# A change to a kernel

A Trainium2 kernel in raw Bass. Each change is traced through the code before it is run; then its result is given, and at the end why.

## The inputs

From the reference program:

~~~python
D_MODEL = 1024
BATCH = 1
SEQ = 512
DEPTH = 1
DEC_BATCH = 8
DEC_SEQ = 1
PAST_LEN = 4096
PAGE_SIZE = 128
N_HEADS_A = 4
DK_A = 128
DV_A = 256
MLSTM_CHUNK = 128
D_B = 1024
N_GROUPS_B = 4
DG_B = D_B // N_GROUPS_B
CHUNK_B = 128
D_FF = 2816
CONV_W = 3
EPS = 1e-6
P_IN = 2 * N_HEADS_A * DK_A + 2 * N_HEADS_A * DV_A + 2 * N_HEADS_A + 2 * D_B + 2 * D_MODEL
kernel_name = "hybrid_mlstm_gmlp_convffn_step"
_drawn_inputs = setup_inputs
def setup_inputs(seed: int = 0) -> dict:
    key = jax.random.key(seed)
    ks = jax.random.split(key, 24)
    nrm = jax.random.normal
    f32 = jnp.float32
    inp = {}
    inp['x_prompt'] = nrm(ks[0], (BATCH, SEQ, D_MODEL), f32)
    inp['x_sample'] = nrm(ks[1], (DEC_BATCH, DEC_SEQ, D_MODEL), f32)
    inp['state_mlstm_C'] = 0.5 * nrm(ks[2], (DEPTH, DEC_BATCH, N_HEADS_A, DV_A, DK_A), f32)
    inp['state_mlstm_n'] = 0.5 * nrm(ks[3], (DEPTH, DEC_BATCH, N_HEADS_A, DK_A), f32)
    inp['state_mlstm_m'] = nrm(ks[4], (DEPTH, DEC_BATCH, N_HEADS_A), f32)
    inp['state_ffn_conv'] = nrm(ks[5], (DEPTH, DEC_BATCH, CONV_W - 1, 2 * D_FF), f32)
    inp['w_in'] = nrm(ks[6], (DEPTH, D_MODEL, P_IN), f32) * D_MODEL ** -0.5
    inp['b_igate'] = -1.0 + 0.1 * nrm(ks[7], (DEPTH, N_HEADS_A), f32)
    inp['b_fgate'] = 3.0 + 0.1 * nrm(ks[8], (DEPTH, N_HEADS_A), f32)
    inp['g_norm1'] = 1.0 + 0.05 * nrm(ks[9], (DEPTH, D_MODEL), f32)
    inp['g_vnorm'] = 1.0 + 0.05 * nrm(ks[10], (DEPTH, D_B), f32)
    inp['w_spatial'] = 0.5 * nrm(ks[11], (DEPTH, N_GROUPS_B, CHUNK_B, CHUNK_B), f32) * CHUNK_B ** -0.5
    inp['b_spatial'] = 1.0 + 0.1 * nrm(ks[12], (DEPTH, N_GROUPS_B, CHUNK_B), f32)
    inp['w_branch_a'] = nrm(ks[13], (DEPTH, N_HEADS_A * DV_A, D_MODEL), f32) * (N_HEADS_A * DV_A) ** -0.5
    inp['w_branch_b'] = nrm(ks[14], (DEPTH, D_B, D_MODEL), f32) * D_B ** -0.5
    inp['w_out'] = nrm(ks[15], (DEPTH, D_MODEL, D_MODEL), f32) * D_MODEL ** -0.5
    inp['g_norm2'] = 1.0 + 0.05 * nrm(ks[16], (DEPTH, D_MODEL), f32)
    inp['w_up'] = nrm(ks[17], (DEPTH, D_MODEL, 2 * D_FF), f32) * D_MODEL ** -0.5
    inp['conv_w'] = nrm(ks[18], (DEPTH, CONV_W, 2 * D_FF), f32) * CONV_W ** -0.5
    inp['conv_b'] = 0.02 * nrm(ks[19], (DEPTH, 2 * D_FF), f32)
    inp['w_down'] = nrm(ks[20], (DEPTH, D_FF, D_MODEL), f32) * D_FF ** -0.5
    inp['g_final'] = 1.0 + 0.05 * nrm(ks[21], (D_MODEL,), f32)
    return inp
def setup_inputs(seed=0):
    import zlib
    import numpy as np
    out = dict(_drawn_inputs(seed))
    spreads = {}
    factors = {'conv_b': 4.364}
    for name, (base, spread) in spreads.items():
        noise = np.random.default_rng([zlib.crc32(name.encode()), seed]).standard_normal(out[name].shape)
        drawn = base * np.exp(spread * noise) if base else spread * noise
        out[name] = __import__('jax').numpy.asarray(drawn.astype(out[name].dtype))
    for name, factor in factors.items():
        out[name] = (out[name] * factor).astype(out[name].dtype)
    return out
~~~

## The kernel

This version passes the check below. Parts that the changes do not touch are left out, as marked.

~~~python
from contextlib import ExitStack
import concourse.bass as bass
from concourse import mybir
F32 = mybir.dt.float32
F32R = mybir.dt.float32r
ALU = mybir.AluOpType
ACT = mybir.ActivationFunctionType
AX_X = mybir.AxisListType.X
P = 128
D_MODEL, SEQ, NB = 1024, 512, 8
NH, DK, DV = 4, 128, 256
NG, D_FF, CONV_W = 4, 2816, 3
EPS = 1e-6
TOK = SEQ + NB
HALF = TOK // 2
KT = D_MODEL // P
NC = SEQ // P
FT = D_FF // P
# ... lines 19 to 31 left out
S_UP = S_WO + 8
S_DN = S_UP + 2 * FT
DN_CUTS = (0, 8, 15, 22)
N_SLOTS = S_DN + 3 * KT
PARTS = (slice(0, 280), slice(280, TOK))
Y_DVE = (5, 6)
CH = 120
XN_AT = ((), (), (), (), (0, 1), (2, 3), (4, 5), (6, 7))
WARM = 10
# ... lines 41 to 47 stand in the diff
B_VB, B_SP, B_K, B_V, B_UNIT = 0, 8, 16, 20, 28
ROWB = 2 * NH * DK
ROW = ROWB + 4 * NH
class At:
    def __init__(self, c, i=None, s=0):
        self.c, self.i, self.s = c, i, s
    def __call__(self, extra=0):
        return self.c + extra if self.i is None else self.i * self.s + (self.c + extra)
    def half(self, extra=0):
        return self.c // 2 + extra if self.i is None else self.i * (self.s // 2) + (self.c // 2 + extra)
    def plus(self, k):
        return At(self.c + k, self.i, self.s)
def hybrid_layer(nc, ins, outs):
    with ExitStack() as ctx:
# ... lines 62 to 64 left out
        assert fence is not None
        def at(name, shape, offset, dt=F32):
            return nc.alloc_sbuf_tensor_at(name, shape, dt, offset=base + offset)
        def sb(name, shape, dt=F32):
            return ctx.enter_context(nc.sbuf_tensor(name, shape, dt))
        def sem(name):
            return ctx.enter_context(nc.semaphore(name))
        XB = KT * TOK * 4
        xh = at("xh", [P, KT, TOK], 0, F32R)
# ... lines 74 to 80 stand in the diff
        xuh = at("xuh", [P, KT, TOK], 2 * XB, F32R)
        xul = at("xul", [P, KT, TOK], 3 * XB, F32R)
        rbc1 = at("rbc1", [P, TOK], 5 * XB + 12288)
        hbh = at("hbh", [P, KT, TOK], 2 * XB, F32R)
        hbl = at("hbl", [P, KT, TOK], 3 * XB, F32R)
        mh = at("mh", [P, KT, TOK], 2 * XB, F32R)
        ml = at("ml", [P, KT, TOK], 3 * XB, F32R)
        actl = at("actl", [P, FT, TOK], 2 * XB, F32R)
        g_tok = at("g_tok", [P, NC, D_MODEL], 4 * XB)
# ... lines 90 to 98 left out
        hal = at("hal", [P, KT, TOK], 5 * XB, F32R)
        so = at("so", [P, KT, TOK], 5 * XB)
        F0 = 79040
        cst = at("cst", [P, 2 * FT, 2, NB], F0)
        cwb = at("cwb", [P, 2 * FT, 4], F0 + 2816)
        sconv = at("sconv", [P, 2 * FT, NB], F0 + 3520)
        nconv = at("nconv", [P, 2 * FT, 2 + NB], F0 + 4928)
        up = [at(f"up{t}", [P, 2 + TOK], F0 + 6688 + 2112 * t) for t in range(2)]
        conv = [at(f"conv{t}", [P, TOK], F0 + 10912 + 2080 * t) for t in range(2)]
# ... lines 108 to 127 stand in the diff
        v_tok = at("v_tok", [P, NC, NH, DVA], Q0 + 16800)
        sd = at("sd", [P, NH, NC, P], Q0 + 33248)
        G0 = Q0 + 16512
# ... lines 131 to 147 left out
        acth = at("acth", [P, FT, TOK], Q0, F32R)
        R0 = 165952
        raw_pair = at("raw_pair", [P, 2, KT * P], R0)
        raw = [raw_pair[:, t, :] for t in range(2)]
        whi = [at(f"whi{t}", [P, KT * P], R0 + 8192 + (4096 + 32) * t, F32R) for t in range(2)]
        wlo = [at(f"wlo{t}", [P, KT * P], R0 + 16384 + 96 + (4096 + 64) * t, F32R) for t in range(2)]
# ... lines 154 to 200 left out
        acc = st("acc", [P, TOK], 0)
# ... lines 202 to 205 left out
        gains = sb("gains", [P, 4, KT])
# ... lines 207 to 228 left out
        out_ps = [ctx.enter_context(nc.psum_tensor(f"out{t}", [P, 2, 512], F32)) for t in range(2)]
# ... lines 230 to 232 left out
        def gate_cols(t, part=0):
# ... lines 234 to 251 left out
        class VPair(Pair):
            def __init__(self, v):
# ... lines 254 to 258 left out
                self.a, self.d = (out_ps[self.t0][:, r, 0:HALF] for r in range(2))
                self.b, self.c = (out_ps[self.t1][:, r, 0:HALF] for r in range(2))
                r0, r1 = raw[self.t0], raw[self.t1]
                self.a11, self.a12, self.a21, self.a22 = r0[:, 0:HW], r0[:, HW:], r1[:, 0:HW], r1[:, HW:]
                self.sums = vsum
                self.factor = (self.a11, self.a12, vsum[:, 3, :], vsum[:, 1, :], vsum[:, 0, :], vsum[:, 2, :], self.a22)
        class DownPair(Pair):
            def __init__(self, i):
# ... lines 267 to 280 stand in the diff
        pairs_w = [Pair(q) for q in range(GATE_PAIRS)]
        pairs_v = [VPair(v) for v in range(V_PAIRS)]
        def vb_slot(j):
            return At(S_FIRST + j if j < 2 else S_VB + j)
        def piece(q):
            return slice(W_CUTS[q] * P, W_CUTS[q + 1] * P)
# ... lines 287 to 313 left out
        w_loaded = [sem(f"w_loaded{t}") for t in range(2)]
        w_hi = sem("w_hi")
        w_lo = sem("w_lo")
        done = sem("slots_done")
        evac = [sem(f"bank_emptied{t}") for t in range(2)]
# ... lines 319 to 377 left out
        s_pd = sem("products_done")
# ... lines 379 to 383 left out
        s_dc = sem("down_product_copied")
        s_nh = sem("branch_half_hi")
        s_nl = sem("branch_half_lo")
# ... lines 387 to 399 left out
        s_ah = sem("hidden_hi")
        s_al = sem("hidden_lo")
        s_nc = sem("conv_rows_kept")
# ... lines 403 to 411 stand in the diff
        s_stdf = sem("final_std")
        s_rf = sem("final_scale")
        s_rp = sem("final_scale_in_psum")
# ... lines 415 to 418 left out
        s_out = sem("outputs_stored")
        s_yout = sem("y_stored")
        s_mp = sem("memory_prepared")
        def evacuated(eng, n):
            eng.wait_ge(evac[n.c % 2], n.half(2))
        block = ctx.enter_context(nc.Block())
        @block.sync
        def _(sp):
            def load(n, src, width=KT * P):
                p = n.c % 2
                if n.c >= 2:
                    sp.wait_ge(w_lo, n(-1))
                sp.dma_start(raw[p][:, 0:width], src).then_inc(w_loaded[p], 16)
# ... lines 432 to 443 left out
            sp.dma_start(gains[:, :, :], ins["gains"]).then_inc(s_g, 16)
# ... lines 445 to 448 left out
            for t in range(2):
                sp.dma_start(raw[t][:, piece(2)], wp[1 + t][:, piece(2)]).then_inc(w_loaded[t], 16)
# ... lines 451 to 456 left out
            for pr in pairs_v:
# ... lines 458 to 462 left out
                sp.dma_start(raw[pr.t0][:, :], wp[n2.c]).then_inc(w_loaded[pr.t0], 16)
# ... lines 464 to 466 left out
                sp.dma_start(raw[pr.t1][:, :], wp[n3.c]).then_inc(w_loaded[pr.t1], 16)
# ... lines 468 to 477 left out
            sp.dma_start(raw[pr.t1][:, :], wp[S_O + 1]).then_inc(w_loaded[pr.t1], 16)
# ... lines 479 to 485 left out
            sp.wait_ge(done, pr.n[1](2))
# ... lines 487 to 501 left out
            for pr in pairs_w:
# ... lines 503 to 506 left out
                sp.dma_start(raw[pr.t0][:, :], wp[n0.c + 1]).then_inc(w_loaded[pr.t0], 16)
                sp.wait_ge(s_pl, 7 * pr.v + 7)
                sp.dma_start(raw[pr.t1][:, :], wp[n0.c + 3]).then_inc(w_loaded[pr.t1], 16)
            load_slots(S_WO, S_DN)
# ... lines 511 to 519 stand in the diff
                load(pr.n[4], down_weights(pr.j, 0))
                load(pr.n[5], down_weights(pr.j + 1, 0))
                src, width = down_slot(pr.i + 1, 0)
                sp.wait_ge(s_sw, 4 * pr.v + 4)
                sp.wait_ge(s_pl, 7 * pr.v + 2)
                sp.dma_start(raw[pr.t0][:, 0:width], src).then_inc(w_loaded[pr.t0], 16)
# ... lines 526 to 532 stand in the diff
            sp.wait_ge(s_y, Y_DVE[0])
            store_y(0, 0, Y_DVE[0])
# ... lines 535 to 541 left out
        def _(act):
            def A(out, in_, func=ACT.Copy, **kw_):
                return act.activation(out, in_, func, **kw_)
            def split(n, width=KT * P):
                p = n.c % 2
                act.wait_ge(w_loaded[p], n.half(1) * 16)
                if n.c >= 2:
                    act.wait_ge(done, n())
                A(whi[p][:, 0:width], raw[p][:, 0:width]).then_inc(w_hi, 1)
            def ready(n):
                act.wait_ge(done, n(2))
            def apart():
                act.wait_ge(done, 1)
# ... lines 555 to 566 left out
            def first_hi(t, q):
                if q < 2:
                    act.wait_ge(s_fw[q], 16)
                else:
                    act.wait_ge(w_loaded[t], 16)
                A(whi[t][:, piece(q)], raw[t][:, piece(q)]).then_inc(s_fh if q < 2 else w_hi, 1)
            act.wait_ge(s_g, 16)
            for k in range(KT):
                act.wait_ge(s_x[k], 16)
                A(xuh[:, k, :], x0[:, k, :], scale=gains[:, 0, k:k + 1]).then_inc(s_xuh, 1)
# ... lines 577 to 579 left out
            for k in range(KT):
                if k == 4:
                    act.wait_ge(w_loaded[0], 32)
                    act.wait_ge(done, At(S_GATE)())
                    A(gate_cols(whi[0]), gate_cols(raw[0])).then_inc(w_hi, 1)
                    A(both(ftmp[0][:, :]), out2(At(S_FIRST))).then_inc(evac[0], 1)
                A(xsq[:, k, :], x0[:, k, :], ACT.Square).then_inc(s_sq, 1)
            split(At(S_VB + 2))
            ready(At(S_FIRST + 1))
            A(both(ftmp[1][:, :]), out2(At(S_FIRST + 1))).then_inc(evac[1], 1)
            act.wait_ge(s_ss1, 1)
            act.wait_ge(s_init, 1)
            A(both(rbc1[:, :]), aux[:, :, 0:HALF], ACT.Sqrt, bias=eps[:, :], scale=1.0 / D_MODEL).then_inc(s_std, 1)
# ... lines 593 to 799 left out
            def by_plain(i):
                n = At(S_BY + 2 * i)
                last = i == WHOLE - 1
# ... lines 803 to 819 left out
            def ay_pair(pr):
# ... lines 821 to 829 left out
                act.wait_ge(w_loaded[pr.t1], n1.half(1) * 16)
                factor_hi(pr, 6)
                act.wait_ge(w_loaded[pr.t0], n2.half(1) * 16)
                act.wait_ge(s_pd, 6 * pr.v + 5)
                A(whi[pr.t0][:, 0:HW], raw[pr.t0][:, 0:HW]).then_inc(s_nh, 1)
# ... lines 835 to 837 left out
                A(whi[pr.t0][:, HW:], raw[pr.t0][:, HW:]).then_inc(w_hi, 3)
# ... lines 839 to 841 left out
                last = pr is pairs_w[-1]
# ... lines 843 to 858 left out
            with act.Fori(0, KT // 2) as i:
                for t in range(2):
# ... lines 861 to 864 left out
                    A(x2h[:, i * 2 + t, :], x1[:, i * 2 + t, :], scale=gains[:, 2, bass.ds(i * 2 + t, 1)]).then_inc(s_x2h, 1)
            def up_step(i, first=False, last=False):
                for t in range(2):
# ... lines 868 to 877 left out
                    A(conv[t][:, 0:SEQ], up[t][:, 2:2 + SEQ], ACT.Identity, scale=cwb[:, f, 2:3], bias=cwb[:, f, 3:4])\
# ... lines 879 to 884 left out
                A(acth[:, i, :], silu[:, :]).then_inc(s_ah, 1)
            up_step(0, True)
# ... lines 887 to 897 stand in the diff
                A(sqa[:, :], x1[:, j, :], ACT.Square).then_inc(s_sqf, 1)
            def dn_gained(j):
                A(xg[:, j, :], x1[:, j, :], scale=gains[:, 3, j:j + 1])
# ... lines 901 to 903 left out
            def down_pair(pr):
                q, n = pr.q, pr.n
                act.wait_ge(w_loaded[pr.t0], n[4].half(1) * 16)
                act.wait_ge(done, n[4]())
# ... lines 908 to 910 left out
                act.wait_ge(done, n[5]())
                factor_hi(pr, 2)
                factor_hi(pr, 3)
# ... lines 914 to 919 stand in the diff
                act.wait_ge(s_pd, 6 * pr.v + 3)
                act.wait_ge(w_loaded[pr.t1], n[5].half(1) * 16)
                factor_hi(pr, 6)
                act.wait_ge(w_loaded[pr.t0], n[6].half(1) * 16)
                act.wait_ge(s_pd, 6 * pr.v + 5)
# ... lines 925 to 931 stand in the diff
            down_combination_hi(2, dtf[:, 2, :, :], 2)
            split(At(S_DN + 3), down_width(2))
            down_combination_hi(1, dtf[:, 1, :, :], 3)
# ... lines 935 to 961 stand in the diff
                A(xg[:, KT - 1, h], x1[:, KT - 1, h], scale=gains[:, 3, KT - 1:KT]).then_inc(s_xg, 1)
            def part_root(a):
                h = PARTS[a]
                act.wait_ge(s_ssf, a + 1)
# ... lines 966 to 974 stand in the diff
            part_gained(1)
            act.wait_ge(s_sp, 2)
            A(rbcf[:, PARTS[1]], scale_copy).then_inc(s_rf, 1)
            for j0, j1 in ((Y_DVE[1], KT - 1), (KT - 1, KT)):
                act.wait_ge(s_yp, KT - Y_DVE[0] + j1 - Y_DVE[1])
                act.dma_start(outs["y"][:, j0:j1, PARTS[1]], y[:, j0:j1, PARTS[1]]).then_inc(s_yout, 16)
        @block.vector
        def _(dve):
            TT, TS, STT = dve.tensor_tensor, dve.tensor_scalar, dve.scalar_tensor_tensor
            def low(n, width=KT * P):
                p = n.c % 2
                dve.wait_ge(w_hi, n(1))
                TT(wlo[p][:, 0:width], raw[p][:, 0:width], whi[p][:, 0:width].bitcast(F32), ALU.subtract)\
                    .then_inc(w_lo, 1)
            def ready(n):
                dve.wait_ge(done, n(2))
# ... lines 991 to 994 left out
            dve.memset(eps[:, :], EPS).then_inc(done, 1)
            dve.memset(mrun[:, :], 0.0).then_inc(s_init, 1)
            dve.memset(ones[:, :], 1.0).then_inc(evac[0], 1)
            dve.memset(nd[:, :, :], 0.0).then_inc(evac[1], 1)
            dve.memset(srt[:, :, :], 0.0).then_inc(tre[0], 1)
            dve.memset(dm[:, :, :, :], 0.0).then_inc(tre[1], 1)
            def first_low(t, q):
                if q < 2:
                    dve.wait_ge(s_fh, 2 * q + t + 1)
                else:
                    dve.wait_ge(w_hi, t + 1)
                TT(wlo[t][:, piece(q)], raw[t][:, piece(q)], whi[t][:, piece(q)].bitcast(F32), ALU.subtract)\
                    .then_inc(s_fl if q < 2 else w_lo, 1)
# ... lines 1008 to 1017 left out
            for k in range(2, KT):
                if k == 4:
                    dve.wait_ge(w_hi, At(S_GATE)(1))
                    TT(gate_cols(whi[0], 1), gate_cols(raw[0]), gate_cols(whi[0]).bitcast(F32), ALU.subtract)\
                        .then_inc(w_lo, 1)
# ... lines 1023 to 1071 left out
            def gate_outputs():
# ... lines 1073 to 1076 left out
                last = mmax[:, :].rearrange("h (c t) -> h c t", c=NC)[:, :, P - 1]
# ... lines 1078 to 1252 left out
            def v_pair(pr):
                (n0, n1, n2, n3), j = pr.n, pr.j
                last = slice(HALF - NB, HALF)
# ... lines 1256 to 1346 left out
            def x_sum(r, k0, h):
                cols = slice(h * HALF, (h + 1) * HALF)
                part = (slice(None), slice(k0, k0 + KT // 2), cols)
# ... lines 1350 to 1358 left out
            def unit_gated(u):
                dve.wait_ge(s_ht, u + 1)
                part = unit_part(u)
                TT(so[part], so[part], aux[:, 1, 0:DV].rearrange("p (a b) -> p a b", a=2), ALU.mult).then_inc(s_p, 1)
            def unit_low(u):
                dve.wait_ge(s_hah, u + 2)
                part = unit_part(u)
# ... lines 1366 to 1398 left out
            def by_plain(i):
                n = At(S_BY + 1 + 2 * i)
                last = i == WHOLE - 1
# ... lines 1402 to 1430 left out
            def ay_pair(pr):
# ... lines 1432 to 1453 left out
                last = pr is pairs_w[-1]
# ... lines 1455 to 1484 left out
            def wo_step(i):
                for t in range(2):
# ... lines 1487 to 1489 left out
                    TT(both(x1[:, j, :]), out2(n), both(xres[:, j, :]), ALU.add).then_inc(evac[n.c % 2], 1)
# ... lines 1491 to 1501 left out
            def hidden_low(i):
                dve.wait_ge(s_ah, i + 1)
                TT(actl[:, i, :], silu[:, :], acth[:, i, :].bitcast(F32), ALU.subtract).then_inc(s_al, 1)
            def quarter_sum(out, k0, h):
                part = (slice(None), slice(k0, k0 + KT // 2), slice(h * HALF, (h + 1) * HALF))
                TT(out, acth[part].bitcast(F32), actl[part].bitcast(F32), ALU.add)
            def up_step(i, first=False, last=False, extra=None):
                for t in range(2):
# ... lines 1510 to 1521 left out
                    if not first:
                        dve.wait_ge(s_nc, i * 2 + (t - 1))
                    TT(both(up[t][:, 2:2 + TOK]), out2(n), both(rbc2[:, :]), ALU.mult).then_inc(evac[n.c % 2], 1)
# ... lines 1525 to 1541 left out
            with dve.Fori(1, FT - 4) as i:
                up_step(i)
            def first_difference():
                TT(act00[:, :, :], act01[:, :, :], act00[:, :, :], ALU.subtract).then_inc(s_bt, 1)
            up_step(FT - 4, extra=lambda: quarter_sum(act00[:, :, :], 0, 0))
            up_step(FT - 3, extra=lambda: quarter_sum(act01[:, :, :], 0, 1))
# ... lines 1548 to 1557 stand in the diff
            def result():
                dve.drain()
                dve.nop().then_inc(s_x2f, 1)
            def dn_squares(j):
                dve.wait_ge(s_sqf, j + 1)
                TT(acc[:, :], acc[:, :], sqa[:, :], ALU.add).then_inc(s_accf, 1)
                dve.drain()
# ... lines 1565 to 1567 left out
            def down_weight_sums(pr):
                for n in pr.n[4:6]:
                    dve.wait_ge(w_loaded[n.c % 2], n.half(1) * 16)
                TT(dsum[:, 0, :], pr.a21, pr.a22, ALU.add).then_inc(s_sw, 1)
                dve.drain()
                TT(dsum[:, 1, :], dsum[:, 0, :], pr.a11, ALU.subtract).then_inc(s_sw, 1)
# ... lines 1574 to 1579 stand in the diff
                factor_low(pr, 0)
                factor_low(pr, 1)
                down_weight_sums(pr)
                factor_low(pr, 2)
# ... lines 1584 to 1589 stand in the diff
                dve.wait_ge(s_dc, pr.i + 1)
                dve.drain()
                TT(part(0, 0), part(0, 0), dtmp[:, 1, :], ALU.add)
# ... lines 1593 to 1595 left out
                TT(wlo[pr.t0][:, 0:HW], raw[pr.t0][:, 0:HW], whi[pr.t0][:, 0:HW].bitcast(F32), ALU.subtract).then_inc(s_nl, 1)
# ... lines 1597 to 1599 left out
                dve.wait_ge(w_hi, n[6](1))
                TT(wlo[pr.t0][:, HW:pr.next_width], raw[pr.t0][:, HW:pr.next_width],
                   whi[pr.t0][:, HW:pr.next_width].bitcast(F32), ALU.subtract).then_inc(w_lo, 3)
                dve.wait_ge(s_pd, 6 * pr.v + 6)
# ... lines 1604 to 1620 stand in the diff
            dve.drain()
            TT(dtf[:, 2, :, :], dtf[:, 1, :, :], act00[:, :, :], ALU.subtract).then_inc(s_bt, 1)
# ... lines 1623 to 1625 left out
            low(At(S_DN + 3), down_width(2))
            down_combination_low(0, act00[:, :, :], 1)
            down_combination_low(2, dtf[:, 2, :, :], 2)
            down_combination_low(1, dtf[:, 1, :, :], 3)
            down_combination_low(3, dtf[:, 3, :, :], 4)
# ... lines 1631 to 1672 stand in the diff
            part_y(1)
        @block.gpsimd
        def _(pool):
# ... lines 1676 to 1685 left out
            pool.wait_ge(done, At(S_VB + 2)(2))
# ... lines 1687 to 1696 left out
            def squares(jt, t):
                pool.wait_ge(tre[t], jt.half(2))
# ... lines 1699 to 1722 left out
            pool.dma_start(outs["v_sample"], gvs[:, :, :]).then_inc(s_out, 16)
            pool.wait_ge(s_gcd, 1)
            pool.memset(v_tok[:, :, :, DV:DVA], 1.0)
            pool.dma_start(outs["m_prompt"], mrun[:, NC:NC + 1]).then_inc(s_out, 16)
# ... lines 1727 to 1741 left out
            pool.dma_start(outs["m_sample"], srt[:, 3, :]).then_inc(s_out, 16)
# ... lines 1743 to 1769 left out
            pool.dma_start(outs["state"], state[:, :, :]).then_inc(s_out, 16)
            pool.wait_ge(done, pairs_w[-1].n[1](2))
            pool.dma_start(xres[:, 0:2, :], ins["x_all"][:, 0:2, :]).then_inc(s_xres, 16)
            pool.wait_ge(done, pairs_w[-1].n[3](2))
            pool.dma_start(xres[:, 2:KT, :], ins["x_all"][:, 2:KT, :]).then_inc(s_xrest, 16)
            pool.wait_ge(done, S_WO + 1)
# ... lines 1776 to 1778 left out
            pool.dma_start(outs["conv_old"], cst[:, :, 1, :]).then_inc(s_out, 16)
# ... lines 1780 to 1788 left out
            for j in range(KT):
# ... lines 1790 to 1792 left out
                pool.tensor_tensor(acc[:, :], acc[:, :], sqa[:, :], ALU.add)
                pool.drain()
            pool.nop().then_inc(s_acc, 1)
            with pool.Fori(0, FT) as i:
                for t in range(2):
                    pool.wait_ge(s_up, i * 2 + (t + 1))
                    pool.tensor_copy(nconv[:, i * 2 + t, :], up[t][:, SEQ:2 + TOK]).then_inc(s_nc, 1)
            pool.wait_ge(s_nc, 2 * FT)
            pool.dma_start(outs["conv_new"], nconv[:, :, :]).then_inc(s_out, 16)
# ... lines 1802 to 1808 stand in the diff
            pool.wait_ge(s_out, 16 * 6)
        @block.tensor
        def _(pe):
            def MM(*a, **k):
                return pe.matmul(*a, **k)
            def tile(n, hi, lo, k0=0, nk=KT, bank=None, use=None, start=True, stop=True, mid=None, mid_at=3, each=None, end=None, mids=None, halves=None):
                p = n.c % 2
                if halves is None:
                    pe.wait_ge(w_lo, n(1))
                else:
                    pe.wait_ge(s_nl, halves)
                if start:
                    pe.wait_ge(evac[p if bank is None else bank], n.half(1) if use is None else use)
                o = out_ps[p if bank is None else bank]
                for k in range(nk):
                    if each is not None:
                        pe.wait_ge(each, k + 1)
                    if halves is not None and k == KT // 2:
                        pe.wait_ge(w_lo, n(1))
# ... lines 1828 to 1837 left out
                m.then_inc(done, 1)
                if end is not None:
                    end()
            def transposes(b, evn, vb=None):
# ... lines 1842 to 1845 left out
                pe.wait_ge(tre[b.c % 2], b.half(1))
# ... lines 1847 to 1856 left out
            pe.wait_ge(evac[0], 1)
            for _ in range(WARM):
                MM(aux[:, 0, 0:P], ones[:, :], ones[:, :], start=True, stop=True)
            def first_pair():
                def part(t, k, wt, x):
                    for a in range(2):
                        m = MM(out_ps[t][:, a, 0:HALF], wt[:, k * P:(k + 1) * P], x[:, k, a * HALF:(a + 1) * HALF],
                               start=k == 0 and wt is whi[t] and x is xuh, stop=k == KT - 1 and wt is wlo[t])
                    return m
                def piece_ready(t, k, first, rest):
                    if k in (0, 2):
                        pe.wait_ge(first, k + t + 1)
# ... lines 1869 to 1955 left out
            def product(pr, f, o, x_hi, x_lo, first=True):
                pe.wait_ge(s_pl, 7 * pr.v + f + 1)
                wh, wl = pr.place(whi, f), pr.place(wlo, f)
                for k in range(KT // 2):
                    w = slice(k * P, (k + 1) * P)
                    MM(o, wh[:, w], x_hi[:, k, :], start=first and k == 0, stop=False)
                    MM(o, wh[:, w], x_lo[:, k, :], start=False, stop=False)
                    m = MM(o, wl[:, w], x_hi[:, k, :], start=False, stop=k == KT // 2 - 1)
                return m
            def x_quarter(k, h):
                part = (slice(None), slice(k * KT // 2, (k + 1) * KT // 2), slice(h * HALF, (h + 1) * HALF))
# ... lines 1967 to 2036 left out
            def branch_tile(pr, hi, lo):
# ... lines 2038 to 2040 left out
                for k in range(KT):
                    if k == KT // 2:
                        pe.wait_ge(w_lo, n(1))
# ... lines 2044 to 2048 left out
                m.then_inc(done, 1)
# ... lines 2050 to 2061 left out
            def norm_sums(ready, count, signal):
                pe.wait_ge(ready, count)
# ... lines 2064 to 2073 left out
            def down_quarter(k, h):
                part = (slice(None), slice(k * KT // 2, (k + 1) * KT // 2), down_cols(h))
                return acth[part], actl[part]
            def down_combination(r):
                return dth[:, r, :, :], dtl[:, r, :, :]
            def down_slot(n, bank, g, start, stop, halves=None, hidden=False):
                p = n.c % 2
                if halves is None:
                    pe.wait_ge(w_lo, n(1))
                else:
                    pe.wait_ge(s_nl, halves)
                for k in range(DN_CUTS[g], DN_CUTS[g + 1]):
                    r = k - DN_CUTS[g]
                    if halves is not None and r == KT // 2:
                        pe.wait_ge(w_lo, n(1))
                    if hidden and r == 0:
                        pe.wait_ge(s_al, FT - 1)
                    if hidden and k == FT - 1:
                        pe.wait_ge(s_al, FT)
                    w = slice(r * P, (r + 1) * P)
                    for wt, x in ((whi[p], acth), (whi[p], actl), (wlo[p], acth)):
                        for h in range(2):
                            m = MM(out_ps[bank][:, h, 0:HALF], wt[:, w], x[:, k, down_cols(h)],
                                   start=start and r == 0 and wt is whi[p] and x is acth,
                                   stop=h in stop and k == DN_CUTS[g + 1] - 1 and wt is wlo[p])
                m.then_inc(done, 1)
# ... lines 2100 to 2160 stand in the diff
            pe.wait_ge(s_dg, 1)
            for spread in (aux[:, 1, 0:2 * CH], scale_copy):
                for c in range(2):
                    m = MM(spread[:, c * CH:(c + 1) * CH], nd[0:CH, 1, c:c + 1].broadcast_to([CH, P]), ident[0:CH, 0:CH],
                           start=True, stop=True)
                m.then_inc(s_sp, 1)
_OUTS = {
    "y": (P, KT, TOK), "state": (P, NH, DVA), "m_prompt": (NH, 1), "conv_new": (P, 2 * FT, 2 + NB),
# ... lines 2169 to 2171 left out
def kernel(**inputs):
# ... lines 2173 to 2177 left out
    def slot(w, c):
        return w[:, c:c + P].reshape(KT, P, P).transpose(1, 0, 2).reshape(P, KT * P)
# ... lines 2180 to 2185 left out
    slots = [gates]
# ... lines 2187 to 2235 left out
~~~

## The check

Each version is built for the chip and then run in the instruction-level simulator with its race detector on. The run must end, and the outputs must be finite and agree with the reference within bounds. A version can fail by a data race, a semaphore race, a deadlock, NaN or inf, wrong values, a read of memory that it has not written, or a refusal by the build. The simulator fills memory that was never written with NaN and refuses most reads of bytes that still belong to an earlier tile.

## Change 1, to the kernel above

~~~diff
--- before.py
+++ after.py
@@ -41,7 +41,7 @@
 GW = 64
 W_CUTS = (0, 2, 4, 8)
 WHOLE = NC + 2
-DOWN_PAIRS = 3
+DOWN_PAIRS = KT // 2
 GATE_PAIRS = KT - WHOLE // 2
 HW = KT * P // 2
 V_PAIRS = 2
@@ -74,7 +74,6 @@
         xl = at("xl", [P, KT, TOK], XB, F32R)
         x2h = at("x2h", [P, KT, TOK], 0, F32R)
         x2l = at("x2l", [P, KT, TOK], XB, F32R)
-        xg = at("xg", [P, KT, TOK], 0)
         xsum = at("xsum", [P, TOK], 0)
         xsq = at("xsq", [P, KT, TOK], XB)
         y = at("y", [P, KT, TOK], XB)
@@ -108,20 +107,23 @@
         silu = at("silu", [P, TOK], F0 + 15072)
         rbc2 = at("rbc2", [P, TOK], F0 + 17152)
         sct = at("sct", [P, 2 * FT, NB], F0 + 6688)
-        LAST = (DN_CUTS[3] - DN_CUTS[2]) * P
         dth = at("dth", [P, 4, KT // 2, HALF], 0, F32R)
         dtl = at("dtl", [P, 4, KT // 2, HALF], XB, F32R)
         dtf = at("dtf", [P, 4, KT // 2, HALF], XB)
         dsum = at("dsum", [P, 4, HW], F0 + 6688)
         dtmp = at("dtmp", [P, 2, HALF], F0 + 14880)
-        whi_last = at("whi_last", [P, LAST], F0 + 6688, F32R)
-        wlo_last = at("wlo_last", [P, LAST], F0 + 6688 + 4096, F32R)
+        LAST = (DN_CUTS[3] - DN_CUTS[2]) * P
+        raw_last = [at("raw_last0", [P, LAST], 7 * XB + FT * TOK * 4), at("raw_last1", [P, LAST], F0)]
+        whi_last = [at(f"whi_last{t}", [P, LAST], 2 * LAST * 4 * t, F32R) for t in range(2)]
+        wlo_last = [at(f"wlo_last{t}", [P, LAST], 2 * LAST * 4 * t + LAST * 4, F32R) for t in range(2)]
+        sq6 = at("sq6", [P, TOK], F0 + 6688)
         assert F0 + 19232 <= 6 * XB
         M0 = 6 * XB
         x0 = at("x0", [P, KT, TOK], M0)
         c_ring = at("c_ring", [P, 4, KT, DK], M0)
         merged = at("merged", [P, KT, TOK], M0)
         x1 = at("x1", [P, KT, TOK], M0)
+        xg = x1
         Q0 = 7 * XB
         qT = at("qT", [P, NH, TOK], Q0)
         k_tok = at("k_tok", [P, NC, NH, DK], Q0 + 8320)
@@ -267,14 +269,17 @@
                 self.q = GATE_PAIRS + i
                 self.v = V_PAIRS + self.q
                 self.i, self.j = i, 2 * i
-                self.n = [At(S_DN + 6 * i + t) for t in range(8)]
+                self.last = i == DOWN_PAIRS - 1
+                self.early = i < DOWN_PAIRS - 2
+                self.n = [At(S_DN + 6 * i + t - 2 * max(i + 3 - DOWN_PAIRS, 0)) for t in range(8)]
                 self.t0, self.t1 = self.n[4].c % 2, self.n[5].c % 2
                 self.p1, self.p6 = (trp[t][:, :, :].rearrange("p a b -> p (a b)")[:, 0:HALF] for t in range(2))
                 self.p5, self.p7 = (aux[:, t, 0:HALF] for t in range(2))
                 r0, r1 = raw[self.t0], raw[self.t1]
                 self.a11, self.a12, self.a21, self.a22 = r0[:, 0:HW], r0[:, HW:], r1[:, 0:HW], r1[:, HW:]
                 self.factor = (self.a11, self.a12, dsum[:, 3, :], dsum[:, 1, :], dsum[:, 0, :], dsum[:, 2, :], self.a22)
-                self.next_width = down_width(0 if i == DOWN_PAIRS - 1 else 1)
+                self.next_width = down_width(1)
+                self.p4 = out_ps[(S_DN + 1) % 2][:, 0, 0:HALF] if self.early else self.p1
         def down_width(g):
             return (DN_CUTS[g + 1] - DN_CUTS[g]) * P
         pairs_d = [DownPair(i) for i in range(DOWN_PAIRS)]
@@ -403,9 +408,8 @@
         s_x2f = sem("result_ready")
         s_sqf = sem("result_squared")
         s_xg = sem("results_gained")
-        s_wh = sem("last_slot_hi")
-        s_wl = sem("last_slot_lo")
         s_half = sem("last_halves_done")
+        s_rl = sem("last_weights_loaded")
         s_sqs = sem("first_half_squares_summed")
         s_accf = sem("final_sums")
         s_ssf = sem("final_broadcast")
@@ -511,9 +515,8 @@
             def down_weights(j, g):
                 return ins["w_dn"][j, :, DN_CUTS[g] * P:DN_CUTS[g + 1] * P]
             def down_slot(i, s):
-                if i < DOWN_PAIRS:
-                    return down_weights(2 * i + s // 2, 1 + s % 2), down_width(1 + s % 2)
-                return down_weights(2 * i + s // 3, s % 3), down_width(s % 3)
+                j = 2 * i + s // 2 if i < DOWN_PAIRS - 1 else 2 * i - 1
+                return down_weights(j, 1 + s % 2), down_width(1 + s % 2)
             for s in range(4):
                 load(At(S_DN + s), *down_slot(0, s))
             for pr in pairs_d:
@@ -526,7 +529,12 @@
                 src, width = down_slot(pr.i + 1, 1)
                 sp.wait_ge(s_pl, 7 * pr.v + 7)
                 sp.dma_start(raw[pr.t1][:, 0:width], src).then_inc(w_loaded[pr.t1], 16)
-                for s in range(2, 4 if pr.i + 1 < DOWN_PAIRS else 6):
+                if pr.i == DOWN_PAIRS - 2:
+                    sp.wait_ge(s_al, FT)
+                    sp.wait_ge(s_out, 16 * 6)
+                    for t in range(2):
+                        sp.dma_start(raw_last[t][:, :], down_weights(KT - 1, 1 + t)).then_inc(s_rl, 16)
+                for s in range(2, 4 if pr.i + 3 < DOWN_PAIRS else 2):
                     load(At(S_DN + 6 * (pr.i + 1) + s), *down_slot(pr.i + 1, s))
             def store_y(a, j0, j1):
                 sp.dma_start(outs["y"][:, j0:j1, PARTS[a]], y[:, j0:j1, PARTS[a]]).then_inc(s_yout, 16)
@@ -887,11 +895,6 @@
             with act.Fori(1, FT - 1) as i:
                 up_step(i)
             up_step(FT - 1, last=True)
-            def split_last():
-                n = At(N_SLOTS - 1)
-                act.wait_ge(w_loaded[n.c % 2], n.half(1) * 16)
-                act.wait_ge(s_nc, 2 * FT)
-                A(whi_last[:, :], raw[n.c % 2][:, 0:LAST]).then_inc(s_wh, 1)
             def dn_square(j):
                 act.wait_ge(s_x2f, j + 1)
                 act.wait_ge(s_accf, j + 1)
@@ -914,6 +917,10 @@
                 act.wait_ge(s_pd, 6 * pr.v + 1)
                 factor_hi(pr, 4)
                 A(dtmp[:, 1, :], pr.p1).then_inc(s_dc, 1)
+                if pr.i > 0:
+                    dn_gained(pr.j - 2)
+                    if not pr.last:
+                        dn_gained(pr.j - 1)
                 act.wait_ge(s_pd, 6 * pr.v + 2)
                 act.wait_ge(s_sw, 4 * pr.v + 4)
                 factor_hi(pr, 5)
@@ -925,7 +932,7 @@
                 A(whi[pr.t0][:, 0:HW], raw[pr.t0][:, 0:HW]).then_inc(s_nh, 1)
                 act.wait_ge(s_pd, 6 * pr.v + 6)
                 A(whi[pr.t0][:, HW:pr.next_width], raw[pr.t0][:, HW:pr.next_width]).then_inc(w_hi, 3)
-                split(n[7], down_width(1 if pr is pairs_d[-1] else 2))
+                split(n[7], down_width(2))
             split(At(S_DN + 2), down_width(1))
             act.wait_ge(done, S_DN + 1)
             down_combination_hi(0, act00[:, :, :], 1)
@@ -935,27 +942,30 @@
             down_combination_hi(3, dtf[:, 3, :, :], 4)
             down_pair(pairs_d[0])
             for pr in pairs_d[1:]:
-                split(pr.n[2], down_width(1))
+                if pr.early:
+                    split(pr.n[2], down_width(1))
                 dn_square(pr.j - 2)
-                split(pr.n[3], down_width(2))
-                dn_square(pr.j - 1)
+                if pr.early:
+                    split(pr.n[3], down_width(2))
+                if not pr.last:
+                    dn_square(pr.j - 1)
                 down_pair(pr)
-            split(At(S_DN + 20), down_width(2))
-            dn_square(4)
-            split(At(S_DN + 21), down_width(0))
+            act.wait_ge(s_rl, 32)
+            for t in range(2):
+                A(whi_last[t][:, :], raw_last[t][:, :]).then_inc(w_hi, 1)
             dn_square(5)
-            split(At(S_DN + 22), down_width(1))
-            split_last()
-            for j in range(KT - 2):
-                dn_gained(j)
-            dn_square(6)
-            dn_gained(6)
+            dn_gained(5)
             table_of_sqrt()
             act.nop().then_inc(s_xg, 1)
-            act.wait_ge(s_accf, KT)
+            def sixth_square(a):
+                h = PARTS[a]
+                act.wait_ge(s_x2f, 2 * a + KT - 1)
+                A(sq6[:, h], x1[:, KT - 2, h], ACT.Square).then_inc(s_sqf, 1)
+                A(xg[:, KT - 2, h], x1[:, KT - 2, h], scale=gains[:, 3, KT - 2:KT - 1])
             def part_square(a):
                 h = PARTS[a]
-                act.wait_ge(s_x2f, KT + a)
+                act.wait_ge(s_x2f, 2 * a + KT)
+                act.wait_ge(s_accf, KT - 1)
                 A(sqa[:, h], x1[:, KT - 1, h], ACT.Square).then_inc(s_sqf, 1)
             def part_gained(a):
                 h = PARTS[a]
@@ -966,9 +976,11 @@
                 A(rbcf[:, h], aux[:, a, 0:h.stop - h.start], ACT.Sqrt, bias=eps[:, :], scale=1.0 / D_MODEL).then_inc(s_stdf, 1)
                 act.wait_ge(s_rf, a + 1)
                 A(aux[:, a, 0:h.stop - h.start], rbcf[:, h]).then_inc(s_rp, 1)
+            sixth_square(0)
             part_square(0)
             part_gained(0)
             part_root(0)
+            sixth_square(1)
             part_square(1)
             act.wait_ge(s_ssf, 2)
             A(nd[0:CH, 0, 0:2], out_ps[S_DN % 2][0:CH, :, 0], ACT.Sqrt, bias=eps[0:CH, :], scale=1.0 / D_MODEL).then_inc(s_stdf, 1)
@@ -1548,10 +1560,6 @@
             up_step(FT - 2, extra=lambda: quarter_sum(act10[:, :, :], KT // 2, 0))
             up_step(FT - 1, last=True, extra=first_difference)
             hidden_low(FT - 1)
-            def low_last():
-                dve.wait_ge(s_wh, 1)
-                TT(wlo_last[:, :], raw[(N_SLOTS - 1) % 2][:, 0:LAST], whi_last[:, :].bitcast(F32), ALU.subtract)\
-                    .then_inc(s_wl, 1)
             def dn_sum(j):
                 bank = (S_DN + j) % 2
                 return TT(both(x1[:, j, :]), out_ps[bank][:, :, 0:HALF], both(x1[:, j, :]), ALU.add).then_inc(evac[bank], 1)
@@ -1574,6 +1582,9 @@
                 dve.drain()
                 TT(dsum[:, 3, :], pr.a12, dsum[:, 1, :], ALU.subtract).then_inc(s_sw, 1)
                 TT(dsum[:, 2, :], pr.a11, pr.a21, ALU.subtract).then_inc(s_sw, 1)
+            def last_low(t):
+                dve.wait_ge(w_hi, At(N_SLOTS - 2 + t)(1))
+                TT(wlo_last[t][:, :], raw_last[t][:, :], whi_last[t][:, :].bitcast(F32), ALU.subtract).then_inc(w_lo, 1)
             def down_pair(pr):
                 q, n, j = pr.q, pr.n, pr.j
                 part = lambda t, h: x1[:, j + t, h * HALF:(h + 1) * HALF]
@@ -1584,6 +1595,10 @@
                 factor_low(pr, 3)
                 factor_low(pr, 4)
                 factor_low(pr, 5)
+                if pr.last:
+                    ready(n[3])
+                    dn_sum(j - 1)
+                    result()
                 dve.wait_ge(s_pd, 6 * pr.v + 3)
                 dn_sum(j)
                 factor_low(pr, 6)
@@ -1604,17 +1619,24 @@
                 dve.drain()
                 TT(dtmp[:, 0, :], dtmp[:, 0, :], pr.p7, ALU.add)
                 TT(part(0, 1), part(0, 1), dtmp[:, 1, :], ALU.add)
-                result()
-                low(n[7], down_width(1 if pr is pairs_d[-1] else 2))
+                if not pr.last:
+                    result()
+                low(n[7], down_width(2))
                 ready(n[5])
-                dn_sum(j + 1)
+                if pr.last:
+                    last_low(0)
+                if pr.early:
+                    dn_sum(j + 1)
+                else:
+                    TT(part(1, 0), part(1, 0), pr.p4, ALU.add)
                 dve.drain()
                 TT(part(1, 0), part(1, 0), dtmp[:, 0, :], ALU.add)
                 dve.drain()
                 TT(dtmp[:, 0, :], dtmp[:, 0, :], pr.p5, ALU.add).then_inc(s_dr, 1)
                 dve.drain()
                 TT(part(1, 1), part(1, 1), dtmp[:, 0, :], ALU.add)
-                result()
+                if pr.early:
+                    result()
             dve.wait_ge(s_nc, 2 * FT)
             quarter_sum(dtf[:, 1, :, :], KT // 2, 1)
             low(At(S_DN + 2), down_width(1))
@@ -1631,42 +1653,44 @@
             dve.memset(acc[:, :], 0.0).then_inc(s_accf, 1)
             down_pair(pairs_d[0])
             for pr in pairs_d[1:]:
-                low(pr.n[2], down_width(1))
+                if pr.early:
+                    low(pr.n[2], down_width(1))
                 dn_squares(pr.j - 2)
-                low(pr.n[3], down_width(2))
-                dn_squares(pr.j - 1)
+                if pr.early:
+                    low(pr.n[3], down_width(2))
+                if not pr.last:
+                    dn_squares(pr.j - 1)
                 down_pair(pr)
-            low(At(S_DN + 20), down_width(2))
-            dn_squares(4)
-            low(At(S_DN + 21), down_width(0))
+            last_low(1)
             dn_squares(5)
-            low(At(S_DN + 22), down_width(1))
-            low_last()
-            ready(At(S_DN + 20))
-            dn_sum(6)
-            result()
-            dn_squares(6)
-            def part_result(a):
-                h = PARTS[a]
-                dve.wait_ge(s_half, a + 1)
-                TT(x1[:, KT - 1, h], out_ps[(S_DN + 1) % 2][:, a, 0:h.stop - h.start], x1[:, KT - 1, h], ALU.add)\
-                    .then_inc(s_x2f, 1)
+            def part_result(t, a):
+                h, j = PARTS[a], KT - 2 + t
+                dve.wait_ge(s_half, 2 * a + t + 1)
+                TT(x1[:, j, h], out_ps[(S_DN + t) % 2][:, a, 0:h.stop - h.start], x1[:, j, h], ALU.add).then_inc(s_x2f, 1)
+            def sixth_squares(a):
+                dve.wait_ge(s_sqf, 2 * a + KT - 1)
+                TT(acc[:, PARTS[a]], acc[:, PARTS[a]], sq6[:, PARTS[a]], ALU.add).then_inc(s_accf, 1)
+                dve.drain()
             def part_scale(a):
                 h = PARTS[a]
                 dve.wait_ge(s_stdf, a + 1)
                 dve.reciprocal(rbcf[:, h], rbcf[:, h]).then_inc(s_rf, 1)
-                dve.wait_ge(s_xg, 1)
-                dve.wait_ge(s_rp, a + 1)
             def part_y(a):
                 h = PARTS[a]
                 for j in range(Y_DVE[a]):
                     TT(y[:, j, h], xg[:, j, h], aux[:, a, 0:h.stop - h.start], ALU.mult).then_inc(s_y, 1)
-            part_result(0)
+            part_result(0, 0)
+            sixth_squares(0)
+            part_result(1, 0)
             dve.wait_ge(s_sqf, KT)
             TT(sqa[:, PARTS[0]], sqa[:, PARTS[0]], acc[:, PARTS[0]], ALU.add).then_inc(s_sqs, 1)
             part_scale(0)
+            part_result(0, 1)
+            dve.wait_ge(s_xg, 1)
+            dve.wait_ge(s_rp, 1)
             part_y(0)
-            part_result(1)
+            sixth_squares(1)
+            part_result(1, 1)
             dve.wait_ge(s_stdf, 2)
             dve.reciprocal(nd[0:CH, 1, 0:2], nd[0:CH, 0, 0:2]).then_inc(s_dg, 1)
             dve.wait_ge(s_sp, 1)
@@ -1802,7 +1826,7 @@
             for a, h in enumerate(PARTS):
                 pool.wait_ge(s_rf, a + 1)
                 for j in range(Y_DVE[a], KT):
-                    pool.wait_ge(s_xg, 1 if j < KT - 1 else a + 2)
+                    pool.wait_ge(s_xg, 1 if j < KT - 2 else a + 2)
                     pool.tensor_tensor(y[:, j, h], xg[:, j, h], rbcf[:, h], ALU.mult).then_inc(s_yp, 1)
             for t in range(4):
                 pool.wait_ge(s_cs[t], 32)
@@ -2100,61 +2124,69 @@
             def down_pair(pr):
                 n, q = pr.n, pr.q
                 banks = [(S_DN + t) % 2 for t in range(2)]
-                for s in range(4):
-                    t, g = s // 2, 1 + s % 2
+                slots = n[0:4] if pr.early else n[2:4]
+                for s, m in enumerate(slots):
+                    t, g = 1 if pr.last else s // 2, 1 + s % 2
+                    stop = ((0, 1) if pr.last else (1,) if s == 3 else ()) if g == 2 else ()
                     if g == 1:
-                        pe.wait_ge(evac[banks[t]], At(S_DN + pr.j + t).half(1))
-                    down_slot(n[s], banks[t], g, g == 1, (1,) if s == 3 else (), pr.v if pr.i > 0 and s == 0 else None, pr.i == 0 and t == 0)
+                        pe.wait_ge(evac[banks[t]], At(S_DN + pr.j + t - (2 if pr.last else 0)).half(1))
+                    down_slot(m, banks[t], g, g == 1, stop, q if pr.i > 0 and s == 0 else None, pr.i == 0 and t == 0)
+                if pr.last:
+                    pe.wait_ge(evac[banks[0]], At(S_DN + pr.j).half(1))
                 if pr.i > 0:
                     pe.wait_ge(s_dr, pr.i)
                 product(pr, 0, pr.p1, *down_quarter(0, 0)).then_inc(s_pd, 1)
-                product(pr, 1, out_ps[banks[0]][:, 0, 0:HALF], *down_quarter(1, 0), first=False).then_inc(s_pd, 1)
-                product(pr, 2, out_ps[banks[0]][:, 1, 0:HALF], *down_quarter(1, 1), first=False).then_inc(s_pd, 1)
+                product(pr, 1, out_ps[banks[0]][:, 0, 0:HALF], *down_quarter(1, 0), first=pr.last).then_inc(s_pd, 1)
+                product(pr, 2, out_ps[banks[0]][:, 1, 0:HALF], *down_quarter(1, 1), first=pr.last).then_inc(s_pd, 1)
                 pe.wait_ge(s_tl, 8 + 2)
                 product(pr, 3, pr.p6, *down_combination(2)).then_inc(s_pd, 1)
                 product(pr, 4, pr.p5, *down_combination(0)).then_inc(s_pd, 1)
                 pe.wait_ge(s_tl, 8 + 3)
                 product(pr, 5, pr.p7, *down_combination(1)).then_inc(s_pd, 1)
                 pe.wait_ge(s_tl, 8 + 4)
-                product(pr, 6, out_ps[banks[1]][:, 0, 0:HALF], *down_combination(3), first=False).then_inc(done, 2)
+                if not pr.early:
+                    pe.wait_ge(s_dc, pr.i + 1)
+                product(pr, 6, pr.p4, *down_combination(3), first=not pr.early).then_inc(done, 2)
             def first_sums():
                 pe.wait_ge(s_sqs, 1)
                 MM(aux[:, 0, PARTS[0]], ones[:, :], sqa[:, PARTS[0]], start=True, stop=True).then_inc(s_ssf, 1)
-            def last_tile():
-                c = N_SLOTS - 3
-                bank = (S_DN + 1) % 2
-                pe.wait_ge(evac[bank], At(S_DN + 1, 3, 2).half(1))
+            def last_tiles():
+                pr = pairs_d[-1]
+                n6, n7 = pr.n[6], pr.n[7]
+                pieces = ((whi[n6.c % 2], wlo[n6.c % 2]), (whi[n7.c % 2], wlo[n7.c % 2]),
+                          (whi_last[0], wlo_last[0]), (whi_last[1], wlo_last[1]))
                 for a, h in enumerate(PARTS):
-                    for q in range(3):
-                        if a == 0 and q < 2:
-                            pe.wait_ge(w_lo, c + q + 1)
-                        if a == 0 and q == 2:
-                            pe.wait_ge(s_wl, 1)
-                        hi, lo = (whi[(c + q) % 2], wlo[(c + q) % 2]) if q < 2 else (whi_last, wlo_last)
-                        for k in range(DN_CUTS[q], DN_CUTS[q + 1]):
-                            w = slice((k - DN_CUTS[q]) * P, (k - DN_CUTS[q] + 1) * P)
-                            o = out_ps[bank][:, a, 0:h.stop - h.start]
-                            MM(o, hi[:, w], acth[:, k, h], start=k == 0, stop=False)
-                            MM(o, hi[:, w], actl[:, k, h], start=False, stop=False)
-                            m = MM(o, lo[:, w], acth[:, k, h], start=False, stop=k == FT - 1)
-                            if a == 1 and k == 4:
-                                first_sums()
-                    m.then_inc(s_half, 1)
+                    for t in range(2):
+                        bank = (S_DN + t) % 2
+                        if a == 0:
+                            pe.wait_ge(evac[bank], At(S_DN + 8 if t == 0 else S_DN + 7).half(1))
+                        o = out_ps[bank][:, a, 0:h.stop - h.start]
+                        for g in (1, 2):
+                            hi, lo = pieces[2 * t + g - 1]
+                            slot = At(n6.c + 2 * t + g - 1)
+                            for k in range(DN_CUTS[g], DN_CUTS[g + 1]):
+                                r = k - DN_CUTS[g]
+                                if a == 0 and slot.c == n6.c and r == 0:
+                                    pe.wait_ge(s_nl, pr.v + 1)
+                                if a == 0 and r == (KT // 2 if slot.c == n6.c else 0):
+                                    pe.wait_ge(w_lo, slot(1))
+                                w = slice(r * P, (r + 1) * P)
+                                MM(o, hi[:, w], acth[:, k, h], start=k == DN_CUTS[1], stop=False)
+                                MM(o, hi[:, w], actl[:, k, h], start=False, stop=False)
+                                m = MM(o, lo[:, w], acth[:, k, h], start=False, stop=k == FT - 1)
+                                if a == 1 and t == 0 and k == DN_CUTS[1] + 4:
+                                    first_sums()
+                        m.then_inc(s_half, 1)
             for pr in pairs_d:
                 down_pair(pr)
-            c = S_DN + 6 * DOWN_PAIRS
-            pe.wait_ge(evac[S_DN % 2], At(S_DN + 2 * DOWN_PAIRS).half(1))
-            down_slot(At(c), S_DN % 2, 0, True, (), pairs_d[-1].v + 1)
-            down_slot(At(c + 1), S_DN % 2, 1, False, ())
-            down_slot(At(c + 2), S_DN % 2, 2, False, (0, 1))
-            last_tile()
-            pe.wait_ge(s_accf, KT)
+            last_tiles()
+            pe.wait_ge(s_accf, KT + 1)
             def chunk(c):
                 return slice(PARTS[1].start + c * CH, PARTS[1].start + (c + 1) * CH)
             sums = out_ps[S_DN % 2]
             for c in range(2):
                 MM(sums[0:CH, c, 0:1], acc[:, chunk(c)], ones[:, 0:1], start=True, stop=False)
-            pe.wait_ge(s_sqf, KT + 1)
+            pe.wait_ge(s_sqf, KT + 2)
             for c in range(2):
                 m = MM(sums[0:CH, c, 0:1], sqa[:, chunk(c)], ones[:, 0:1], start=False, stop=True)
             m.then_inc(s_ssf, 1)
~~~

### Trace

1. Hunks in order.
- `DOWN_PAIRS` goes from 3 to 4. `xg` becomes an alias of `x1`.
- New SBUF names: `raw_last[0..1]`, `whi_last[0..1]`, `wlo_last[0..1]`, `sq6`.
- `DownPair` gets `last`, `early`, a new slot list `n` and `p4` (a bank half, or `trp`).
- Semaphores `s_wh` and `s_wl` go, `s_rl` comes.
- SP: `down_slot` picks its column anew, two loads go to `raw_last`, and the load loop is shortened.
- ACT: the old last splits go, `dn_gained` moves into the pairs, `sixth_square` and new `s_x2f` counts come in.
- DVE: `last_low`, an early `dn_sum(j - 1)`, `part_result(t, a)` and `sixth_squares` come in.
- Pool: the `s_xg` threshold changes.
- PE: `down_pair` takes fewer slots, its halves argument goes from `pr.v` to `q`, and `last_tiles` handles columns 6 and 7.

2. Slot numbers. `n[t] = S_DN + 6i + t - 2*max(i-1, 0)`. Pair 0 has 0..7 past S_DN, pair 1 has 6..13, pair 2 has 10..17, pair 3 has 14..21. Pair 1's n[6], n[7] are 12, 13, which are pair 2's n[2], n[3]. Pair 2's 16, 17 are pair 3's n[2], n[3]. Pair 3's n[6], n[7] are 20, 21. The two extra slots are 22 and 23, and `N_SLOTS` is S_DN+24. `last_low(t)` waits for `w_hi` at S_DN+23 and S_DN+24. ACT's sequence, 3 for slots 18..20, then `split(n[7])`, then two more, reaches exactly these. The numbering closes.

3. Space. XB = 8*520*4 = 16640.
- `raw_last0` starts at 116480+45760 = 162240 and takes 896*4 = 3584, ending at 165824, below R0 = 165952.
- `raw_last1` covers F0..F0+3584, over `cst`, `cwb` and the start of `sconv`. The load waits `s_al` for FT and `s_out` for 96. Pool's last printed wait is also `16 * 6`, so all those stores are in.
- The last split buffers take 0..14336, inside `dth` (16640 bytes).

4. Is `dth` still being read when ACT writes `whi_last`? ACT first runs `split(n[7])` of pair 3, which waits `done` at S_DN+21. Counting the initial increment, that means slots through S_DN+19 are done, and product 6's `then_inc(done, 2)` supplies the last two. Every product has finished by then. `last_low(0)` stands after `ready(n[5])`, the same count. Closed.

5. Bank counts.
- Bank 0 is emptied by `dn_sum(0)`, (2), (4), (6), so `last_tiles` waiting for `At(S_DN + 8).half(1)` is right.
- Bank 1 is emptied by columns 1, 3 and 5. Column 5 is emptied in the last pair by `dn_sum(j - 1)`, and `At(S_DN + 7).half(1)` fits.
- For pair 3's slots the wait is S_DN+6+1-2 = S_DN+5, which is after column 3. Good.
- `p4` is `p1` in pairs 2 and 3. PE waits `s_dc` at i+1, which ACT raises after copying `p1`. Good.

6. The halves argument. `down_slot(m, ..., q if pr.i > 0 and s == 0 else None, ...)` leads to `pe.wait_ge(s_nl, halves)`. How many increments does `s_nl` have? The passing code waited `pr.v` here and `pairs_d[-1].v + 1` for the slot after pair 2, that is V_PAIRS+GATE_PAIRS+3. The down pairs give three and the gate pairs one each, so the left-out v part must give at least two for that wait to end. `last_tiles` still waits `pr.v + 1`. So before down pair i the finished count is `pr.v` = q+2.

7. Run pair 1 with q = GATE_PAIRS+1. The two v pairs and GATE_PAIRS gate pairs have already raised `s_nl` to GATE_PAIRS+2 before any down pair, so the wait is met beforehand. PE then reads at r = 0..3 `whi[p][:, w]` and `wlo[p][:, w]` of slot S_DN+6, that is, columns 0:HW. Their writers are ACT's `A(whi[pr.t0][:, 0:HW], ...).then_inc(s_nh, 1)` and DVE's `TT(wlo[pr.t0][:, 0:HW], ...).then_inc(s_nl, 1)` of pair 0. The wait on `w_lo` at S_DN+7 comes only at `r == KT // 2`.

8. Could another wait of PE cover those writes?
- `evac[banks[0]]` at `At(S_DN + 2).half(1)` is raised by `dn_sum(0)`, which DVE issues before `factor_low(pr, 6)` and hence before the half write.
- PE's `s_pl` wait for product 6 is raised by that `factor_low`, again before it.
- `s_dr` is waited after the slots, too late.
- `w_lo` for slot S_DN+6 comes only in the second half.

So no edge leads from pair 0's half write to PE's first reads. The engines run independently, and by the Trainium skill's architecture overview order between them comes only from semaphores. The copies may well finish in time while products 5 and 6 run, but nothing orders them. The race is real, and it recurs for slots 12 and 16 in pairs 2 and 3.

9. Which columns are loaded? `j = 2 * i + s // 2 if i < DOWN_PAIRS - 1 else 2 * i - 1`. i = 0, 1, 2 give columns 0/1, 2/3, 4. i = 3 gives 5, as pair 3 needs. The last pair calls `down_slot(4, 0)` and `down_slot(4, 1)`, giving 7. `raw_last` also takes `down_weights(KT - 1, 1 + t)`, column 7. `last_tiles` pairs t = 0, slots 20 and 21, with bank `S_DN % 2`, which `part_result(0, a)` adds to `x1[:, 6]`. Column 6 therefore receives column 7's weights for 14 of 22 hidden blocks. That is finite and plainly wrong, but it only shows when `y` is compared.

10. Remaining places. `s_half` counts 2a+t+1 match PE's order of increments. For `s_x2f`, columns 0..5 give 6, then the parts give 7, 8, 9, 10, matching `2 * a + KT - 1` and `2 * a + KT`. `s_accf` is 1 from the memset plus six for columns 0..5, then two more, so KT+1 is reached. `s_sqf` reaches KT+2. `first_sums` needs `s_sqs`, which DVE raises without needing the a = 1 tiles. No cycle of waits appears. ACT gains `x1[:, j]` in place after its own square of that column, and DVE's adds to it are ordered by `s_x2f`.

11. Weighing. Two faults stand. The PE read of slot S_DN+6's first half is unordered with the ACT and DVE writes, and is met during the run at down pair 1. The wrong column for output block 6 is certain but is seen only at the comparison after the run. With the race detector on, the unordered read should be reported first. Should it stay silent, wrong values would follow.

Verdict before the run: it fails with a data race (chance of passing: 2 in 100).

### Result

The version failed with a data race.

~~~text
RaceCondition: Single-core race (core 0)
READ(whi1_126) without proper synchronization with prior op WRITE(whi1_126) which is Activation instruction #581, but this READ is only synchronized with Activation instructions through #580.
Prior Instruction I-1732 : ACT Activation wait:S[products_done]>=47 out=[dt.float32r@whi1_126_set:[[1024, 128], [1, 512]]] in=[dt.float32@raw_pair_124_set+1024:[[2048, 128], [1, 512]], 0, 1, 0] func=ActivationFunctionType.Copy  update:S[branch_half_hi]++1
Current Instruction I-8447 :  PE Matmult wait:S[branch_half_lo]>=6 out=[dt.float32@out1_set:[[1024, 128], [1, 260]]] in=[dt.float32r@acth_123_set+4160:[[11440, 128], [1, 260]], dt.float32r@whi1_126_set:[[1024, 128], [1, 128]]] start_tensor_calc=True stop_tensor_calc=False tile_size=(128, 128) tile_position=(0, 0) 
~~~

## Trying a fix

Steps 6 to 8 found it. PE waits branch_half_lo>=6, which is pair 1's `q`; ACT's write waits products_done>=47 = 6*7+5, pair 0's. The halves count must be `pr.v`, 8. Step 9's wrong column is mended too: `i + 2` gives 5, then 6.

~~~diff
--- before.py
+++ after.py
@@ -516,5 +516,5 @@
                 return ins["w_dn"][j, :, DN_CUTS[g] * P:DN_CUTS[g + 1] * P]
             def down_slot(i, s):
-                j = 2 * i + s // 2 if i < DOWN_PAIRS - 1 else 2 * i - 1
+                j = 2 * i + s // 2 if i < DOWN_PAIRS - 1 else i + 2
                 return down_weights(j, 1 + s % 2), down_width(1 + s % 2)
             for s in range(4):
@@ -2131,5 +2131,5 @@
                     if g == 1:
                         pe.wait_ge(evac[banks[t]], At(S_DN + pr.j + t - (2 if pr.last else 0)).half(1))
-                    down_slot(m, banks[t], g, g == 1, stop, q if pr.i > 0 and s == 0 else None, pr.i == 0 and t == 0)
+                    down_slot(m, banks[t], g, g == 1, stop, pr.v if pr.i > 0 and s == 0 else None, pr.i == 0 and t == 0)
                 if pr.last:
                     pe.wait_ge(evac[banks[0]], At(S_DN + pr.j).half(1))
~~~

Waits of 8, 9 and 10 before pairs 1 to 3 each count the preceding pair's half write, and DVE's low half follows ACT's high half. No cycle arises, since those writes need only earlier products. Slots 20 and 21 now carry column 6, and `raw_last` column 7. The remaining risk is a left-out tensor under `raw_last0` or a left-out wait around `xg`, now aliased to `x1`; the printed counts otherwise close. Chance of passing: 88 in 100.

The patched version passed the check.

The run confirms that the two edits together pass, on the simulator and not on a chip. It cures the race: no order is added beyond the half writes that PE reads, and four down pairs stay. The column edit was not run alone, so its effect is not separated. That DVE's low half follows ACT's high half rests on a left-out line, likely a wait on `s_nh`; the pass agrees with it.

## Why change 1 failed

The rule that engines are ordered only by semaphores is in the Trainium skill's architecture overview. Before the change `down_slot` was given `pr.v`, a count that includes the v pairs' increments, so PE stood behind both writes, high and low, of the reused slot's first half. A chip could multiply stale weights if PE ran ahead; not run. For the column, each output block needs its own weights for every hidden block that its tile sums.

The trace in hindsight. The forecast was right. Step 7 decided it, with step 8, which showed that no other printed wait covers the writes; both hold. Step 6 inferred the two `s_nl` increments of the v part, whose lines are left out, as are those that raise `s_nl` in the gate pairs, and the patched version supports the count: its waits of 8, 9, 10 and 11 all end, which with one increment from each of the 4 down pairs and 5 gate pairs needs at least two from the v part. The failing run settles pair 1 only; the same race in pairs 2 and 3 (waits 7 and 8, needed 9 and 10) was not run by itself. Step 9's second fault is real by the code: `2 * i - 1` at i = 4 gives column 7 where 6 is due. The patched version mends it with `i + 2`; that fault's own outcome was not run.

To carry over. When a change swaps the index in a wait on a semaphore that earlier phases also raise, count all increments made before the phase and check that the threshold can be met only after the write it guards, unless another wait already orders that write.
